# A change to a kernel

A Trainium2 kernel in Tile. Each change is traced through the code before it is run; then its result is given, and at the end why.

## The inputs

From the reference program:

~~~python
D_MODEL = 1024
BATCH = 1
SEQ = 2048
DEPTH = 1
DEC_BATCH = 8
DEC_SEQ = 8
PAST_LEN = 16384
PAGE_SIZE = 128
MIX_WIDTH = D_MODEL
RET_HEADS = 4
RET_DK = (MIX_WIDTH // 2) // RET_HEADS
RET_DV = RET_DK
RET_W = RET_HEADS * RET_DK
HG_HEADS = 4
HG_DK = (MIX_WIDTH - RET_W) // HG_HEADS
HG_DV = HG_DK
HG_W = HG_HEADS * HG_DK
IN_COLS = 4 * RET_W + 4 * HG_W
D_FF = 4 * D_MODEL
CHUNK = 64
ROPE_BASE = 10000.0
NORM_EPS = 1e-6
kernel_name = "retnet_hgrn2_parallel_heads_step"
_drawn_inputs = setup_inputs
def setup_inputs(seed: int = 0) -> dict:
    key = jax.random.key(seed)
    ks = jax.random.split(key, 16)
    f32 = jnp.float32
    nrm = lambda k, shape, s: jax.random.normal(k, shape, f32) * s
    return {
        "x_prompt": nrm(ks[0], (BATCH, SEQ, D_MODEL), 1.0),
        "x_sample": nrm(ks[1], (DEC_BATCH, DEC_SEQ, D_MODEL), 1.0),
        "state_ret": nrm(ks[2], (DEPTH, DEC_BATCH, RET_HEADS, RET_DK, RET_DV), 0.3),
        "state_hgrn": nrm(ks[3], (DEPTH, DEC_BATCH, HG_HEADS, HG_DK, HG_DV), 0.3),
        "norm_mix_w": 1.0 + nrm(ks[4], (DEPTH, D_MODEL), 0.02),
        "w_in": nrm(ks[5], (DEPTH, D_MODEL, IN_COLS), D_MODEL ** -0.5),
        "ret_norm_w": 1.0 + nrm(ks[6], (DEPTH, RET_DV), 0.02),
        "hgrn_norm_w": 1.0 + nrm(ks[7], (DEPTH, HG_DV), 0.02),
        "lb_logits": nrm(ks[8], (DEPTH + 1, HG_W), 0.5),
        "w_out": nrm(ks[9], (DEPTH, MIX_WIDTH, D_MODEL), MIX_WIDTH ** -0.5),
        "norm_ffn_w": 1.0 + nrm(ks[10], (DEPTH, D_MODEL), 0.02),
        "w_up": nrm(ks[11], (DEPTH, D_MODEL, D_FF), D_MODEL ** -0.5),
        "w_down": nrm(ks[12], (DEPTH, D_FF, D_MODEL), D_FF ** -0.5),
        "final_norm_w": 1.0 + nrm(ks[13], (D_MODEL,), 0.02),
    }
def setup_inputs(seed=0):
    import zlib
    import numpy as np
    out = dict(_drawn_inputs(seed))
    spreads = {}
    factors = {'ret_norm_w': 6.779, 'hgrn_norm_w': 6.822, 'norm_ffn_w': 3.486, 'final_norm_w': 2.737}
    for name, (base, spread) in spreads.items():
        noise = np.random.default_rng([zlib.crc32(name.encode()), seed]).standard_normal(out[name].shape)
        drawn = base * np.exp(spread * noise) if base else spread * noise
        out[name] = __import__('jax').numpy.asarray(drawn.astype(out[name].dtype))
    for name, factor in factors.items():
        out[name] = (out[name] * factor).astype(out[name].dtype)
    return out
~~~

## The kernel

This version passes the check below. Parts that the changes do not touch are left out, as marked.

~~~python
from collections import deque
from contextlib import ExitStack
import numpy as np
import concourse.bass as bass
from concourse import mybir
F32 = mybir.dt.float32
F32R = mybir.dt.float32r
U8 = mybir.dt.uint8
AF = mybir.ActivationFunctionType
ALU = mybir.AluOpType
P = 128
D = 1024
KB = D // P
# ... lines 14 to 16 left out
NS = NSEQ * SLEN
PAST = 16384
H = 4
DK = 128
FF = 4096
EPS = 1e-6
C = 128
SLAB = 768
NSLAB = 52
LEVELS = (64, 32, 16, 8, 4, 2)
NLV = len(LEVELS) + 2
GAM = [1.0 - 2.0 ** (-5.0 - h) for h in range(H)]
GROUPS = ((NS, 0, 640), (0, 640, 640), (0, 1280, 768))
NT = NS + SEQ
WT = 1024
N_IN, N_OUT, N_UP, N_DN = 32, 8, 32, 32
W_OUT0 = N_IN
W_UP0 = W_OUT0 + N_OUT
W_DN0 = W_UP0 + N_UP
NW = W_DN0 + N_DN
C_ID = 0
C_RM = C_ID + P
C_RS = C_RM + H * P
C_GQ = C_RS + H * P
C_GS = C_GQ + H * P
C_KS = C_GS + H * NS
C_KSS = C_KS + H
C_SM = C_KSS + H
NCONST = C_SM + NSEQ
V_MIX, V_FFN, V_FIN, V_RN, V_HN, V_LB = 0, 8, 16, 24, 25, 26
NVEC = V_LB + 2 * H
def constants():
# ... lines 49 to 53 left out
    same = (s // SLEN == t // SLEN) & (s < NS) & (t < NS)
    for h, g in enumerate(GAM):
        dec = np.where(s <= t, g ** np.maximum(t - s, 0), 0.0) * sc
        c[:, C_RM + h * P:C_RM + (h + 1) * P] = dec
        c[:, C_RS + h * P:C_RS + (h + 1) * P] = np.where(same, dec, 0.0)
# ... lines 59 to 74 left out
    cs = np.zeros((P, 2, NT), np.float32)
# ... lines 76 to 85 left out
def lay_out_weights(w_in, w_out, w_up, w_down):
# ... lines 87 to 89 left out
    for part, p in in_blocks():
# ... lines 91 to 98 left out
    wo = w_out.reshape(2, H, P, KB, P)
    for ps in (range(0, H - 1), range(H - 1, H)):
        bl = [wo[kind, p, :, n] for n in range(KB) for p in ps for kind in (1, 0)]
# ... lines 102 to 104 left out
    wu = w_up.reshape(KB, P, FF // P, P)
# ... lines 106 to 114 left out
class Kernel:
    def __init__(self, tc, I, O):
        self.tc, self.nc, self.I, self.O = tc, tc.nc, I, O
        self.sides = deque()
    def tick(self):
        while self.sides:
            try:
                next(self.sides[0])
                return
            except StopIteration:
                self.sides.popleft()
    def flush(self):
        while self.sides:
            for _ in self.sides.popleft():
                pass
    def get(self, dt=F32):
        return self.sl.tile([P, SLAB], dt, tag="slab", name="slab")
# ... lines 132 to 143 stand in the diff
            self.wts[j] = (hi, lo)
            self.w_next += 1
        return self.wts[i]
    def next_weight(self):
        i = self.w_use
        self.w_use += 1
        r = self.weight(i)
        self.wts.pop(i - 4, None)
        return r
    def take(self, n):
        out = []
        for _ in range(n):
            if not self.blocks:
                hi, lo = self.next_weight()
# ... lines 158 to 176 stand in the diff
        self.nc.vector.tensor_tensor(out=lo[:, :T], in0=src[:, :T], in1=hi.bitcast(F32)[:, :T], op=ALU.subtract)
    def v2(self, slab, g):
        return slab[:, :g.T].rearrange("p (h t) -> p h t", h=2)
    def rsqrt(self, out, src, scratch, eps):
        self.nc.scalar.activation(scratch, src, AF.Ln, bias=eps)
        self.nc.scalar.activation(out, scratch, AF.Exp, scale=-0.5)
    def sigmoid(self, out, src):
        self.nc.scalar.activation(out, src, AF.Sigmoid)
        with self.tc.high_priority():
            self.tc.keep_in_program_order(self.nc.scalar.preload_act_table_set("natural_log_exp_and_others"))
    def mm(self, cols=512):
        return self.pm.tile([P, 512], F32, tag="mm", name="mm")[:, :cols]
    def build(self):
        nc, tc, I = self.nc, self.tc, self.I
        with ExitStack() as ctx:
# ... lines 192 to 197 stand in the diff
            self.w_next = self.w_use = 0
# ... lines 199 to 210 stand in the diff
            self.ones_d = cp.tile([P, P], F32, name="ones_d")
            self.ones_h = cp.tile([P, P], F32, name="ones_h")
            nc.vector.memset(self.ones_d, 1.0 / D)
            nc.vector.memset(self.ones_h, 1.0 / DK)
            eps = cp.tile([P, 2], F32, name="eps")
            nc.vector.memset(eps[:, 0:1], EPS)
            nc.vector.memset(eps[:, 1:2], EPS * DK)
            self.eps, self.eps_h = eps[:, 0:1], eps[:, 1:2]
            self.con, self.vec, self.msk = con, vec, msk
            self.ident = con[:, C_ID:C_ID + P]
            gs = []
            off = 0
            for ns, p0, n in GROUPS:
                g = type("G", (), {})()
                g.ns, g.p0, g.n, g.T, g.off = ns, p0, n, ns + n, off
                off += g.T
                nch = n // C
                first = nch // 2
# ... lines 229 to 236 stand in the diff
                nc.scalar.dma_start(t[:, :4 * P], I["msk"][:, i * P:(i + 4) * P])
                nc.gpsimd.tensor_copy(msk[:, i:i + 4], t[:, :4 * P].rearrange("p (m t) -> p m t", t=P))
            self.reset = cp.tile([P, P + NS], F32, name="reset")
            nc.gpsimd.memset(self.reset, 1.0)
            nc.gpsimd.memset(self.reset[:, P:].rearrange("p (c t) -> p c t", t=SLEN)[:, :, 0:1], 0.0)
            self.S = cp.tile([P, 2 * H, P], F32, name="S")
            self.AT = [cp.tile([P, 3, P], F32, name=f"AT{i}") for i in range(2)]
            for a in self.AT:
# ... lines 245 to 248 left out
            for i, g in enumerate(gs):
                if i:
                    self.sides.append(self.finish(gs[i - 1]))
                self.mix(g)
                self.out_proj(g)
# ... lines 254 to 261 stand in the diff
        t = cp.tile([P, 6, H], F32, name="lbt")
        self.lb = cp.tile([P, H], F32, name="lb")
        self.a1 = cp.tile([P, H], F32, name="a1")
        self.na1 = cp.tile([P, H], F32, name="na1")
        mx, e0, e1, sm = t[:, 0], t[:, 1], t[:, 2], t[:, 3]
        nc.vector.tensor_tensor(out=mx, in0=l0, in1=l1, op=ALU.max)
        nc.vector.tensor_tensor(out=t[:, 4], in0=l0, in1=mx, op=ALU.subtract)
        nc.vector.tensor_tensor(out=t[:, 5], in0=l1, in1=mx, op=ALU.subtract)
        nc.scalar.activation(t[:, 1:3], t[:, 4:6], AF.Exp)
        nc.vector.tensor_tensor(out=sm, in0=e0, in1=e1, op=ALU.add)
        nc.vector.reciprocal(sm, sm)
        nc.vector.tensor_tensor(out=self.lb, in0=e0, in1=sm, op=ALU.mult)
        nc.vector.tensor_scalar(out=self.a1, in0=self.lb, scalar1=-1.0, scalar2=1.0, op0=ALU.mult, op1=ALU.add)
        nc.vector.tensor_scalar(out=self.na1, in0=self.a1, scalar1=-1.0, scalar2=None, op0=ALU.mult)
    def x_block(self, g, kb):
        s = self.get()
        o = KB * g.off + kb * g.T
        self.nc.sync.dma_start(s[:, :g.T], self.I["x"][:, o:o + g.T])
        return s
    def mean_sq(self, g, sq_sum):
        T2 = g.T // 2
        out = []
        for hf in range(2):
            ps = self.mm(T2)
            self.nc.tensor.matmul(ps, self.ones_d, sq_sum[:, hf * T2:(hf + 1) * T2], start=True, stop=True)
            out.append(ps)
        return out
    def add_square(self, g, acc, src):
        nc, T = self.nc, g.T
        t = self.get()
        nc.scalar.activation(t[:, :T], src[:, :T], AF.Square)
        if acc is None:
            return t
        nc.gpsimd.tensor_tensor(out=acc[:, :T], in0=acc[:, :T], in1=t[:, :T], op=ALU.add)
        return acc
# ... lines 297 to 334 stand in the diff
            if prev is not None:
                self.gates(g, prev)
            self.project(g, p, b)
            self.flush()
            self.sides.append(self.mixer(g, p, b))
            prev = b
# ... lines 341 to 368 stand in the diff
            xs, q = self.get(), self.get()
            nc.scalar.copy(self.v2(xs, g)[0:64], pj[64:128])
            nc.scalar.copy(self.v2(xs, g)[64:128], pj[0:64])
            nc.vector.tensor_tensor(out=self.v2(q, g), in0=pj, in1=self.v2(g.cos, g), op=ALU.mult)
            nc.gpsimd.tensor_tensor(out=xs[:, :T], in0=xs[:, :T], in1=g.sin[:, :T], op=ALU.mult)
            nc.vector.tensor_tensor(out=q[:, :T], in0=q[:, :T], in1=xs[:, :T], op=ALU.add)
# ... lines 375 to 383 stand in the diff
                for kb in range(KB):
                    hh, hl = g.h[kb]
                    cols = slice((kb % 4) * 256, (kb % 4 + 1) * 256)
                    wh, wl = w[kb // 4][0][:, cols], w[kb // 4][1][:, cols]
# ... lines 388 to 400 stand in the diff
        for i in range(2):
            s = self.get()
            self.nc.sync.dma_start(s[:, :512].rearrange("p (s v) -> p s v", v=P),
                                   src[4 * i:4 * i + 4, h].rearrange("s d v -> d s v"))
            out.append(s)
        return out
    def sample_queries(self, g, q):
        for i in range(2):
            z = g.qm[i][:, 32 * i:32 * i + 4 * 136].rearrange("p (s r) -> p s r", r=136)[:, :, 0:SLEN]
            self.nc.gpsimd.tensor_copy(z, q[:, 32 * i:32 * i + 32].rearrange("p (s r) -> p s r", r=SLEN))
    def sample_out(self, g, po, v, AT, s0):
        nc = self.nc
        nc.tensor.matmul(po[:, 0:P], v, AT, start=True, stop=False)
        for i in range(2):
            for s in range(4):
                nc.tensor.matmul(po[:, 0:P], s0[i][:, s * P:(s + 1) * P], g.qm[i][:, s * P:(s + 1) * P],
                                 start=False, stop=i == 1 and s == 3)
    def sample_update(self, v, kt, s0, which, h, decay):
        nc = self.nc
        dst = self.O["ret_s"] if which == 0 else self.O["hg_s"]
        for i in range(2):
            vm = self.get()
            v3 = vm[:, :512].rearrange("p (s v) -> p s v", v=P)
            m = self.con[:, C_SM + 4 * i:C_SM + 4 * i + 4]
            nc.vector.tensor_tensor(out=v3, in0=v.unsqueeze(1).to_broadcast([P, 4, P]),
                                    in1=m.unsqueeze(2).to_broadcast([P, 4, P]), op=ALU.mult)
            ps = self.mm()
            nc.tensor.matmul(ps, kt, vm[:, :512], start=True, stop=True)
            st = s0[i][:, :512]
            st3 = st.rearrange("p (s v) -> p s v", v=P)
            if which == 0:
                nc.vector.scalar_tensor_tensor(out=st, in0=st, scalar=decay, in1=ps, op0=ALU.mult, op1=ALU.add)
            else:
                nc.gpsimd.tensor_tensor(out=st3, in0=st3, in1=decay[:, 4 * i:4 * i + 4].unsqueeze(2).to_broadcast([P, 4, P]), op=ALU.mult)
                nc.vector.tensor_tensor(out=st, in0=st, in1=ps, op=ALU.add)
            nc.sync.dma_start(dst[4 * i:4 * i + 4, h].rearrange("s d v -> d s v"), st3)
    def transposes(self, src, cols, scale=None):
        nc = self.nc
        out = self.get()
        for i in range(0, len(cols), 3):
            part = cols[i:i + 3]
            ps = self.mm(len(part) * P)
            for j, c in enumerate(part):
                nc.tensor.transpose(ps[:, j * P:(j + 1) * P], src[:, c], self.ident)
            dst = out[:, i * P:(i + len(part)) * P]
            if scale is None:
# ... lines 447 to 452 stand in the diff
        return (0 if g.ns and seg[0] == 0 else a), g.ns + C * (seg[-1] + 1)
    def mixer(self, g, p, b):
        nc, T, n0 = self.nc, g.T, g.ns
        con, msk = self.con, self.msk
        n = g.n // C
        q, k, f = b["q"], b["k"], b["f"]
        rq, rk = b["rq"], b["rk"]
        cols = [slice(n0 + C * c, n0 + C * (c + 1)) for c in range(n)]
        lf, bb = self.get(), self.get()
        nc.scalar.activation(lf[:, :T], f[:, :T], AF.Ln)
        for c in cols:
            nc.vector.tensor_tensor_scan(out=bb[:, c], data0=self.reset[:, :C], data1=lf[:, c], initial=0.0,
                                         op0=ALU.mult, op1=ALU.add)
        if n0:
            nc.vector.tensor_tensor_scan(out=bb[:, :NS], data0=self.reset[:, P:], data1=lf[:, :NS], initial=0.0,
                                         op0=ALU.mult, op1=ALU.add)
        def blocks(x, w, a):
            return x[:, a:T].rearrange("p (n h m) -> p n h m", h=2, m=w)
        def level(w):
            a = 0 if w < SLEN else n0
            dd, qk = self.get(), self.get()
            nb = (T - a) // (2 * w)
            B4, D4, Q4 = blocks(bb, w, a), blocks(dd, w, a), blocks(qk, w, a)
            mid = B4[:, :, 0, w - 1:w].to_broadcast([P, nb, w])
            nc.gpsimd.tensor_tensor(out=D4[:, :, 0, :], in0=mid, in1=B4[:, :, 0, :], op=ALU.subtract)
            nc.gpsimd.tensor_tensor(out=D4[:, :, 1, :], in0=B4[:, :, 1, :], in1=mid, op=ALU.subtract)
            nc.scalar.activation(dd[:, a:T], dd[:, a:T], AF.Exp)
# ... lines 480 to 486 stand in the diff
                for j, c in enumerate(seg):
# ... lines 488 to 531 stand in the diff
            nc.gpsimd.tensor_tensor(out=kd[:, a:e].rearrange("p (n m) -> p n m", m=w),
                                    in0=b3[:, :, w - 1:w].to_broadcast([P, (e - a) // w, w]), in1=b3, op=ALU.subtract)
# ... lines 534 to 550 stand in the diff
        )
        o = [self.get(), self.get()]
        g.o[p] = o
        todo = []
        for i, seg in enumerate(g.segs):
            a, e = self.seg_cols(g, seg)
            po = [self.po.tile([P, 512], F32, tag="po", name="po") for _ in range(2)]
            if a == 0 and n0:
# ... lines 559 to 565 stand in the diff
                yield
                self.sample_out(g, po[1], b["vs"][1], self.ATs, s0)
                last = eb[:, :NS].rearrange("p (s j) -> p s j", j=SLEN)[:, :, SLEN - 1]
                self.sample_update(b["vs"][1], kts_h, s0, 1, p, last)
# ... lines 570 to 581 stand in the diff
                    psS = ps[:, hd * P:(hd + 1) * P]
                    if first:
                        nc.vector.tensor_copy(S, psS)
                    else:
                        dec = eb[:, cols[c].stop - 1:cols[c].stop] if hd else GAM[p] ** C
                        nc.vector.scalar_tensor_tensor(out=S, in0=S, scalar=dec, in1=psS, op0=ALU.mult, op1=ALU.add)
                for t in todo:
                    t()
                todo = []
                yield
# ... lines 592 to 599 stand in the diff
        sq, og = self.get(), self.get()
        nc.scalar.activation(sq[:, :n], po[:, :n], AF.Square)
        nc.vector.tensor_tensor(out=og[:, :n], in0=po[:, :n], in1=gate[:, a:e], op=ALU.mult)
        def rest():
            ps = self.mm(n)
            nc.tensor.matmul(ps, self.ones_h, sq[:, :n], start=True, stop=True)
# ... lines 606 to 621 stand in the diff
            pj = self.proj(g, self.take(2 * (H - 1)), acts)
            acc = self.get()
# ... lines 624 to 631 stand in the diff
            nc.vector.tensor_tensor(out=self.v2(acc, g), in0=pj, in1=self.v2(acc, g), op=ALU.add)
            wf = self.vec[:, V_FFN + n:V_FFN + n + 1]
# ... lines 634 to 650 stand in the diff
    def up(self, g):
        nc, T = self.nc, g.T
        u = []
        for _ in range(4):
            pj = self.proj(g, self.take(KB), g.h2)
            r, hi, lo = self.get(), self.getr(), self.getr()
            nc.scalar.activation(self.v2(r, g), pj, AF.Relu)
            nc.scalar.activation(hi[:, :T], r[:, :T], AF.Square)
            nc.vector.tensor_tensor(out=r[:, :T], in0=r[:, :T], in1=r[:, :T], op=ALU.mult)
# ... lines 660 to 674 stand in the diff
        for f in range(8):
            if f == 6 and nxt is not None:
                self.sides.append(self.norm_in(nxt))
# ... lines 678 to 707 stand in the diff
    from concourse.bass_utils import run_bass_kernel_spmd as _run
    a = {k: np.asarray(v) for k, v in inputs.items()}
    x = np.concatenate([a["x_sample"].reshape(NS, D), a["x_prompt"].reshape(SEQ, D)], 0)
    parts, off = [], 0
    for ns, p0, n in GROUPS:
        T = ns + n
        parts.append(x[off:off + T].T.reshape(KB, P, T).transpose(1, 0, 2).reshape(P, KB * T))
        off += T
    con, msk, cs = constants()
    col = lambda v: v.reshape(-1, P).T
    lbl = a["lb_logits"].reshape(2 * H, DK).T
    vec = np.concatenate([col(a["norm_mix_w"]), col(a["norm_ffn_w"]), col(a["final_norm_w"]),
                          col(a["ret_norm_w"]), col(a["hgrn_norm_w"]), lbl], 1)
    arrays = {
# ... lines 722 to 725 left out
        "vec": vec,
        "con": con,
        "msk": msk,
        "cs": cs,
    }
    arrays = {k: np.ascontiguousarray(v) for k, v in arrays.items()}
    outs = {
        "y": (P, KB * NT),
        "ret_p": (H, DK, DK),
        "hg_p": (H, DK, DK),
        "ret_so": (NSEQ, H, DK, DK),
# ... lines 737 to 739 left out
    I = {k: nc.dram_tensor(k, v.shape, mybir.dt.from_np(v.dtype), kind="ExternalInput").ap() for k, v in arrays.items()}
    O = {k: nc.dram_tensor(k, s, F32, kind="ExternalOutput").ap() for k, s in outs.items()}
# ... lines 742 to 746 left out
    rows, off = [], 0
    for ns, p0, n in GROUPS:
        T = ns + n
# ... lines 750 to 760 left out
~~~

## The check

Each version is built for the chip and then run in the instruction-level simulator with its race detector on. The run must end, and the outputs must be finite and agree with the reference within bounds. A version can fail by a data race, a semaphore race, a deadlock, NaN or inf, wrong values, a read of memory that it has not written, or a refusal by the build. The simulator fills memory that was never written with NaN and refuses most reads of bytes that still belong to an earlier tile. Tile gives a tile its slot at its first write; tiles of one tag take their slots in the order in which the code first writes them, while other ready work may be reordered; a deadlock over slots is found when the kernel is built.

## Change 1, to the kernel above

~~~diff
--- before.py
+++ after.py
@@ -132,12 +132,12 @@
     def getr(self):
         return self.get(F32R)
     def weight(self, i):
-        while self.w_next < min(i + 1 + self.ahead, len(GROUPS) * NW):
+        while self.w_next < min(i + 1 + self.ahead, len(self.stream)):
             j = self.w_next
             raw = self.wp.tile([P, WT], F32, tag="raw", name="raw", bufs=2)
             hi = self.wp.tile([P, WT], F32R, tag="hi", name="hi")
             lo = self.wp.tile([P, WT], F32R, tag="lo", name="lo")
-            self.nc.sync.dma_start(raw, self.I["w"][self.order[j % NW]])
+            self.nc.sync.dma_start(raw, self.I["w"][self.stream[j]])
             self.nc.scalar.copy(hi, raw)
             eng = self.nc.gpsimd if j % 4 else self.nc.vector
             eng.tensor_tensor(out=lo, in0=raw, in1=hi.bitcast(F32), op=ALU.subtract)
@@ -158,19 +158,17 @@
                 self.blocks.extend((hi[:, k * P:(k + 1) * P], lo[:, k * P:(k + 1) * P]) for k in range(WT // P))
             out.append(self.blocks.popleft())
         return out
-    def proj(self, g, blocks, acts):
+    def proj(self, g, blocks, acts, halves=(0, 1)):
         T2 = g.T // 2
         pj = self.pj.tile([P, 2, 512], F32, tag="pj", name="pj")
         n = len(blocks)
         for j, ((wh, wl), (ah, al)) in enumerate(zip(blocks, acts)):
             for q, (w, a) in enumerate(((wh, ah), (wh, al), (wl, ah))):
-                for hf in range(2):
+                for hf in halves:
                     self.nc.tensor.matmul(
                         pj[:, hf, :T2], w, a[:, hf * T2:(hf + 1) * T2],
                         start=j == 0 and q == 0, stop=j == n - 1 and q == 2)
-            if j < n - 1 and j % 3 == 2:
-                self.tick()
-        self.tick()
+            self.tick()
         return pj[:, :, :T2]
     def cut(self, src, hi, lo, T):
         self.nc.scalar.copy(hi[:, :T], src[:, :T])
@@ -192,6 +190,7 @@
             cp = ctx.enter_context(tc.tile_pool(name="cp", bufs=1))
             self.wp = ctx.enter_context(tc.tile_pool(name="wp", bufs=3))
             self.sl = ctx.enter_context(tc.tile_pool(name="sl", bufs=NSLAB))
+            self.small = ctx.enter_context(tc.tile_pool(name="small", bufs=2))
             self.pj = ctx.enter_context(tc.tile_pool(name="pj", bufs=2, space=bass.MemoryType.PSUM))
             self.pm = ctx.enter_context(tc.tile_pool(name="pm", bufs=2, space=bass.MemoryType.PSUM))
             self.po = ctx.enter_context(tc.tile_pool(name="po", bufs=2, space=bass.MemoryType.PSUM))
@@ -199,12 +198,13 @@
             self.ahead = 2
             self.wts = {}
             self.blocks = deque()
-            self.order = list(range(W_UP0))
+            order = list(range(W_UP0))
             up = [[W_UP0 + 4 * f + i for i in range(4)] for f in range(8)]
             dn = [[W_DN0 + 4 * f + i for i in range(4)] for f in range(8)]
-            self.order += up[0]
+            order += up[0]
             for f in range(8):
-                self.order += (up[f + 1] if f < 7 else []) + dn[f]
+                order += (up[f + 1] if f < 7 else []) + dn[f]
+            self.stream = order * len(GROUPS) + dn[7]
             con = cp.tile([P, NCONST], F32, name="con")
             vec = cp.tile([P, NVEC], F32, name="vec")
             msk = cp.tile([P, 2 * NLV, P], U8, name="msk")
@@ -229,8 +229,11 @@
                 g.segs = [list(range(first)), list(range(first, nch))]
                 gs.append(g)
             nc.scalar.dma_start(vec, I["vec"])
-            for _ in self.norm_in(gs[0]):
-                pass
+            first = self.norm_in(gs[0])
+            self.weight(0)
+            for _ in range(KB):
+                next(first)
+            self.sides.append(first)
             nc.scalar.dma_start(con, I["con"])
             for i in range(0, 2 * NLV, 4):
                 t = self.get()
@@ -254,8 +257,6 @@
                 self.ffn(g, gs[i + 1] if i + 1 < len(gs) else None)
             nc.sync.dma_start(self.O["ret_p"].rearrange("h d v -> d h v"), self.S[:, :H])
             nc.sync.dma_start(self.O["hg_p"].rearrange("h d v -> d h v"), self.S[:, H:])
-            for _ in self.finish(gs[-1]):
-                pass
     def lower_bounds(self, cp):
         nc = self.nc
         l0, l1 = self.vec[:, V_LB:V_LB + H], self.vec[:, V_LB + H:V_LB + 2 * H]
@@ -297,38 +298,46 @@
     def norm_in(self, g):
         nc, T, T2 = self.nc, g.T, g.T // 2
         acc = None
+        g.h = []
         for kb in range(KB):
-            x = self.x_block(g, kb)
+            x, hi, lo = self.x_block(g, kb), self.getr(), self.getr()
+            w = self.vec[:, V_MIX + kb:V_MIX + kb + 1]
+            nc.scalar.activation(hi[:, :T], x[:, :T], AF.Copy, scale=w)
+            nc.vector.scalar_tensor_tensor(out=lo[:, :T], in0=x[:, :T], scalar=w, in1=hi.bitcast(F32)[:, :T],
+                                           op0=ALU.mult, op1=ALU.subtract)
             acc = self.add_square(g, acc, x)
-            yield
-        for _ in range(3):
+            g.h.append((hi, lo))
+            yield
+        cs = self.I["cs"].rearrange("p (a t) -> p a t", a=2)
+        g.cos, g.sin = self.get(), self.get()
+        nc.sync.dma_start(g.cos[:, :T], cs[:, 0, g.off:g.off + T])
+        nc.sync.dma_start(g.sin[:, :T], cs[:, 1, g.off:g.off + T])
+        for _ in range(4):
             yield
         rs, ln = self.get(), self.get()
         for hf, ps in enumerate(self.mean_sq(g, acc)):
             sl = slice(hf * T2, (hf + 1) * T2)
             self.rsqrt(rs[:, sl], ps, ln[:, sl], self.eps)
-        g.h = []
-        for kb in range(KB):
-            x = self.x_block(g, kb)
-            t, hi, lo = self.get(), self.getr(), self.getr()
-            nc.vector.scalar_tensor_tensor(
-                out=t[:, :T], in0=x[:, :T], scalar=self.vec[:, V_MIX + kb:V_MIX + kb + 1], in1=rs[:, :T],
-                op0=ALU.mult, op1=ALU.mult)
-            self.cut(t, hi, lo, T)
-            g.h.append((hi, lo))
-            if kb % 2:
-                yield
+        g.rs = rs
+        yield
+        g.starts = ([0] if g.ns else []) + [g.ns + C * c for c in range(g.n // C)]
+        g.rt = self.small.tile([P, 2, 8], F32, tag="rt", name="rt")
+        for i in range(0, len(g.starts), 3):
+            part = g.starts[i:i + 3]
+            ps = self.mm(len(part) * P)
+            for j, c in enumerate(part):
+                nc.tensor.matmul(ps[:, j * P:(j + 1) * P], acc[:, c:c + C], self.ones_d, start=True, stop=True)
+            m = len(part)
+            self.rsqrt(g.rt[:, 0, i:i + m], ps.rearrange("p (c t) -> p c t", t=P)[:, :, 0], g.rt[:, 1, i:i + m], self.eps)
+        for t in (g.cos, g.sin):
+            nc.gpsimd.tensor_tensor(out=t[:, :T], in0=t[:, :T], in1=rs[:, :T], op=ALU.mult)
     def mix(self, g):
-        nc, T = self.nc, g.T
-        cs = self.I["cs"].rearrange("p (a t) -> p a t", a=2)
-        g.cos, g.sin = self.get(), self.get()
-        nc.sync.dma_start(g.cos[:, :T], cs[:, 0, g.off:g.off + T])
-        nc.sync.dma_start(g.sin[:, :T], cs[:, 1, g.off:g.off + T])
+        nc = self.nc
         if g.ns:
             g.qm = [self.get(), self.get()]
             for q in g.qm:
                 nc.gpsimd.memset(q, 0.0)
-        g.o = {}
+        g.o, g.oc = {}, {}
         prev = None
         for p in range(H):
             b = {}
@@ -341,28 +350,35 @@
         self.gates(g, prev)
     def block(self, g):
         return self.proj(g, self.take(KB), g.h)
+    def normed(self, g, pj):
+        z = self.get()
+        self.nc.vector.tensor_tensor(out=self.v2(z, g), in0=pj, in1=self.v2(g.rs, g), op=ALU.mult)
+        return z[:, :g.T]
     def gates(self, g, b):
         for key, col in (("gh", V_HN), ("gr", V_RN)):
-            pj = self.block(g)
+            z = self.normed(g, self.block(g))
             sg, q = self.get(), self.get()
-            self.sigmoid(self.v2(sg, g), pj)
-            self.nc.vector.scalar_tensor_tensor(out=self.v2(q, g), in0=pj, scalar=self.vec[:, col:col + 1], in1=self.v2(sg, g),
+            self.sigmoid(sg[:, :g.T], z)
+            self.nc.vector.scalar_tensor_tensor(out=q[:, :g.T], in0=z, scalar=self.vec[:, col:col + 1], in1=sg[:, :g.T],
                                                 op0=ALU.mult, op1=ALU.mult)
             b[key] = q
     def project(self, g, p, b):
         nc, T = self.nc, g.T
         pj = self.block(g)
-        sg, f, k = self.get(), self.get(), self.get()
-        self.sigmoid(self.v2(sg, g), pj)
-        nc.vector.tensor_scalar(out=f[:, :T], in0=sg[:, :T], scalar1=self.a1[:, p:p + 1], scalar2=self.lb[:, p:p + 1],
+        if p == 0 and g.p0 == 0:
+            self.flush()
+        sg = self.normed(g, pj)
+        f, k = self.get(), self.get()
+        self.sigmoid(sg, sg)
+        nc.vector.tensor_scalar(out=f[:, :T], in0=sg, scalar1=self.a1[:, p:p + 1], scalar2=self.lb[:, p:p + 1],
                                 op0=ALU.mult, op1=ALU.add)
-        nc.gpsimd.tensor_scalar(out=k[:, :T], in0=sg[:, :T], scalar1=self.na1[:, p:p + 1], scalar2=self.a1[:, p:p + 1],
+        nc.gpsimd.tensor_scalar(out=k[:, :T], in0=sg, scalar1=self.na1[:, p:p + 1], scalar2=self.a1[:, p:p + 1],
                                 op0=ALU.mult, op1=ALU.add)
         b["f"], b["k"] = f, k
-        pj = self.block(g)
+        z = self.normed(g, self.block(g))
         sg, q = self.get(), self.get()
-        self.sigmoid(self.v2(sg, g), pj)
-        nc.vector.tensor_tensor(out=self.v2(q, g), in0=pj, in1=self.v2(sg, g), op=ALU.mult)
+        self.sigmoid(sg[:, :T], z)
+        nc.gpsimd.tensor_tensor(out=q[:, :T], in0=z, in1=sg[:, :T], op=ALU.mult)
         b["q"] = q
         for key in ("rq", "rk"):
             pj = self.block(g)
@@ -375,9 +391,8 @@
             b[key] = q
         w = [self.next_weight(), self.next_weight()]
         b["vs"], b["vc"] = None, []
-        starts = ([0] if g.ns else []) + [g.ns + C * c for c in range(g.n // C)]
-        for i0 in range(0, len(starts), 3):
-            part = starts[i0:i0 + 3]
+        for i0 in range(0, len(g.starts), SLAB // 256):
+            part = g.starts[i0:i0 + SLAB // 256]
             pj = self.pj.tile([P, 2, 512], F32, tag="pj", name="pjv").rearrange("p a b -> p (a b)")
             v = self.get()
             for i, s in enumerate(part):
@@ -388,13 +403,16 @@
                     for q, (a, ww) in enumerate(((hh, wh), (hh, wl), (hl, wh))):
                         nc.tensor.matmul(pj[:, i * 256:(i + 1) * 256], a[:, s:s + C], ww,
                                          start=kb == 0 and q == 0, stop=kb == KB - 1 and q == 2)
-                self.tick()
+                    if kb % 4 == 3:
+                        self.tick()
                 pair = (v[:, i * 256:i * 256 + P], v[:, i * 256 + P:(i + 1) * 256])
                 if g.ns and s == 0:
                     b["vs"] = pair
                 else:
                     b["vc"].append(pair)
-            nc.scalar.copy(v[:, :256 * len(part)], pj[:, :256 * len(part)])
+            for i in range(len(part)):
+                cc = slice(i * 256, (i + 1) * 256)
+                nc.scalar.activation(v[:, cc], pj[:, cc], AF.Copy, scale=g.rt[:, 0, i0 + i:i0 + i + 1])
     def sample_states(self, which, h):
         out = []
         src = self.I["ret_s"] if which == 0 else self.I["hg_s"]
@@ -447,6 +465,7 @@
                 nc.scalar.copy(dst, ps)
             else:
                 nc.scalar.activation(dst, ps, AF.Copy, scale=scale)
+            yield
         return [out[:, i * P:(i + 1) * P] for i in range(len(cols))]
     def seg_cols(self, g, seg):
         a = g.ns + C * seg[0]
@@ -480,7 +499,7 @@
             nc.vector.tensor_tensor(out=Q4[:, :, 0, :], in0=D4[:, :, 0, :], in1=blocks(k, w, a)[:, :, 0, :], op=ALU.mult)
             nc.vector.tensor_tensor(out=Q4[:, :, 1, :], in0=D4[:, :, 1, :], in1=blocks(q, w, a)[:, :, 1, :], op=ALU.mult)
             return qk
-        def scores(i, lhs, rhs):
+        def kept(i, lhs, rhs):
             for seg, at in zip(g.segs, self.AT):
                 m = len(seg)
                 ps = self.mm(m * P)
@@ -488,44 +507,68 @@
                     nc.tensor.matmul(ps[:, j * P:(j + 1) * P], lhs[:, cols[c]], rhs[:, cols[c]], start=True, stop=True)
                 nc.vector.copy_predicated(at[:, :m], msk[:, i].unsqueeze(1).to_broadcast([P, m, P]),
                                           ps.rearrange("p (c t) -> p c t", t=P))
+                yield
             if n0 and (i >= len(LEVELS) or LEVELS[i] < SLEN):
                 ps = self.mm(P)
                 nc.tensor.matmul(ps, lhs[:, :P], rhs[:, :P], start=True, stop=True)
                 nc.vector.copy_predicated(self.ATs, msk[:, NLV + i], ps)
+                yield
+        def corners(w, qk):
+            nb = P // (2 * w)
+            for seg, at in zip(g.segs, self.AT):
+                m = len(seg)
+                ps = self.mm(m * nb * w)
+                for j, c in enumerate(seg):
+                    for r in range(nb):
+                        s0 = cols[c].start + 2 * w * r
+                        nc.tensor.matmul(ps[0:w, (r * m + j) * w:(r * m + j + 1) * w], qk[:, s0:s0 + w], qk[:, s0 + w:s0 + 2 * w],
+                                         start=True, stop=True)
+                for r in range(nb):
+                    nc.scalar.copy(at[2 * w * r:2 * w * r + w, :m, 2 * w * r + w:2 * w * (r + 1)],
+                                   ps[0:w, r * m * w:(r + 1) * m * w].rearrange("p (c t) -> p c t", t=w))
+                yield
+        def ret_scores():
+            for seg in g.segs:
+                m, c0 = len(seg), seg[0] * P
+                ps = self.mm(m * P)
+                for j, c in enumerate(seg):
+                    nc.tensor.matmul(ps[:, j * P:(j + 1) * P], rk[:, cols[c]], rq[:, cols[c]], start=True, stop=True)
+                nc.vector.tensor_tensor(out=atr[:, c0:c0 + m * P].rearrange("p (c t) -> p c t", t=P), in0=ps.rearrange("p (c t) -> p c t", t=P),
+                                        in1=con[:, C_RM + p * P:C_RM + (p + 1) * P].unsqueeze(1).to_broadcast([P, m, P]), op=ALU.mult)
+                yield
+            if n0:
+                ps = self.mm(P)
+                nc.tensor.matmul(ps, rk[:, :P], rq[:, :P], start=True, stop=True)
+                nc.vector.tensor_tensor(out=ats, in0=ps, in1=con[:, C_RS + p * P:C_RS + (p + 1) * P], op=ALU.mult)
+                yield
         qk = {0: level(LEVELS[0])}
         yield
-        scores(NLV - 1, k, q)
+        atr = self.get()
+        ats = self.get()[:, :P] if n0 else None
+        yield from ret_scores()
         qk[1] = level(LEVELS[1])
+        yield
+        yield from kept(NLV - 1, k, q)
         nc.gpsimd.tensor_tensor(out=f[:, :T], in0=f[:, :T], in1=q[:, :T], op=ALU.mult)
-        yield
-        scores(0, qk[0], qk[0])
         qk[2] = level(LEVELS[2])
         yield
-        atr = self.get()
-        for seg in g.segs:
-            m, c0 = len(seg), seg[0] * P
-            ps = self.mm(m * P)
-            for j, c in enumerate(seg):
-                nc.tensor.matmul(ps[:, j * P:(j + 1) * P], rk[:, cols[c]], rq[:, cols[c]], start=True, stop=True)
-            nc.vector.tensor_tensor(out=atr[:, c0:c0 + m * P].rearrange("p (c t) -> p c t", t=P), in0=ps.rearrange("p (c t) -> p c t", t=P),
-                                    in1=con[:, C_RM + p * P:C_RM + (p + 1) * P].unsqueeze(1).to_broadcast([P, m, P]), op=ALU.mult)
-        if n0:
-            ps = self.mm(P)
-            nc.tensor.matmul(ps, rk[:, :P], rq[:, :P], start=True, stop=True)
-            nc.vector.tensor_tensor(out=atr[:, n * P:(n + 1) * P], in0=ps, in1=con[:, C_RS + p * P:C_RS + (p + 1) * P], op=ALU.mult)
-        for i in range(3, len(LEVELS)):
-            qk[i] = level(LEVELS[i])
-            yield
-            scores(i - 2, qk[i - 2], qk[i - 2])
-        ktr = self.transposes(rk, cols, con[:, C_KS + p:C_KS + p + 1])
-        if n0:
-            kts_r = self.transposes(rk, [slice(0, P)], con[:, C_KSS + p:C_KSS + p + 1])[0]
+        yield from corners(LEVELS[0], qk[0])
+        qk[3] = level(LEVELS[3])
+        yield
+        yield from corners(LEVELS[1], qk[1])
+        qk[4] = level(LEVELS[4])
         nc.gpsimd.tensor_tensor(out=rq[:, n0:T].rearrange("p (c t) -> p c t", t=C), in0=rq[:, n0:T].rearrange("p (c t) -> p c t", t=C),
                                 in1=con[:, C_GQ + p * P:C_GQ + (p + 1) * P].unsqueeze(1).to_broadcast([P, n, C]), op=ALU.mult)
         if n0:
             nc.gpsimd.tensor_tensor(out=rq[:, :NS], in0=rq[:, :NS], in1=con[:, C_GS + p * NS:C_GS + (p + 1) * NS], op=ALU.mult)
         yield
-        scores(len(LEVELS) - 2, qk[len(LEVELS) - 2], qk[len(LEVELS) - 2])
+        ktr = yield from self.transposes(rk, cols, con[:, C_KS + p:C_KS + p + 1])
+        if n0:
+            kts_r = (yield from self.transposes(rk, [slice(0, P)], con[:, C_KSS + p:C_KSS + p + 1]))[0]
+        yield from kept(2, qk[2], qk[2])
+        qk[5] = level(LEVELS[5])
+        yield
+        yield from kept(3, qk[3], qk[3])
         eb, kd = self.get(), self.get()
         for a, e, w in ((n0, T, C),) + (((0, n0, SLEN),) if n0 else ()):
             b3 = bb[:, a:e].rearrange("p (n m) -> p n m", m=w)
@@ -534,17 +577,14 @@
         nc.scalar.activation(kd[:, :T], kd[:, :T], AF.Exp)
         nc.vector.tensor_tensor(out=kd[:, :T], in0=kd[:, :T], in1=k[:, :T], op=ALU.mult)
         nc.scalar.activation(eb[:, :T], bb[:, :T], AF.Exp)
-        yield
-        i = len(LEVELS) - 1
-        scores(i, qk[i], qk[i])
         nc.gpsimd.tensor_tensor(out=q[:, :T], in0=q[:, :T], in1=eb[:, :T], op=ALU.mult)
         yield
-        scores(NLV - 2, k, f)
-        yield
-        kth = self.transposes(kd, cols)
+        yield from kept(NLV - 2, k, f)
+        yield from kept(4, qk[4], qk[4])
+        kth = yield from self.transposes(kd, cols)
         if n0:
-            kts_h = self.transposes(kd, [slice(0, P)])[0]
-        yield
+            kts_h = (yield from self.transposes(kd, [slice(0, P)]))[0]
+        yield from kept(5, qk[5], qk[5])
         heads = (
             (0, self.S[:, p], rq, ktr, lambda i, c: atr[:, c * P:(c + 1) * P]),
             (1, self.S[:, H + p], q, kth, lambda i, c: self.AT[i][:, c - g.segs[i][0]]),
@@ -559,7 +599,7 @@
                 s0 = self.sample_states(0, p)
                 self.sample_queries(g, rq)
                 yield
-                self.sample_out(g, po[0], b["vs"][0], atr[:, n * P:(n + 1) * P], s0)
+                self.sample_out(g, po[0], b["vs"][0], ats, s0)
                 self.sample_update(b["vs"][0], kts_r, s0, 0, p, GAM[p] ** SLEN)
                 s0 = self.sample_states(1, p)
                 self.sample_queries(g, q)
@@ -570,12 +610,13 @@
                 yield
             for c in seg:
                 first = g.p0 == 0 and c == 0
-                ps = self.mm(2 * P)
                 for hd, S, qd, kt, at in heads:
                     dst = po[hd][:, cols[c].start - a:cols[c].stop - a]
                     nc.tensor.matmul(dst, b["vc"][c][hd], at(i, c), start=True, stop=first)
                     if not first:
                         nc.tensor.matmul(dst, S, qd[:, cols[c]], start=False, stop=True)
+                yield
+                ps = self.mm(2 * P)
                 for hd, S, qd, kt, at in heads:
                     nc.tensor.matmul(ps[:, hd * P:(hd + 1) * P], kt[c], b["vc"][c][hd], start=True, stop=True)
                 for hd, S, qd, kt, at in heads:
@@ -592,8 +633,12 @@
             for hd in range(2):
                 todo.append(self.gate_norm(g, po[hd], a, e, b["gh" if hd else "gr"], self.eps_h if hd else self.eps, o[hd]))
         yield
+        yield
         for t in todo:
             t()
+            yield
+        if p == H - 1:
+            self.cut_heads(g, p)
     def gate_norm(self, g, po, a, e, gate, eps, o):
         nc = self.nc
         n = e - a
@@ -606,16 +651,17 @@
             self.rsqrt(sq[:, :n], ps, sq[:, :n], eps)
             nc.vector.tensor_tensor(out=o[:, a:e], in0=og[:, :n], in1=sq[:, :n], op=ALU.mult)
         return rest
+    def cut_heads(self, g, p):
+        g.oc[p] = []
+        for hd in (1, 0):
+            hi, lo = self.getr(), self.getr()
+            self.cut(g.o[p][hd], hi, lo, g.T)
+            g.oc[p].append((hi, lo))
     def out_proj(self, g):
         nc, T = self.nc, g.T
-        def cut_heads(p):
-            out = []
-            for hd in (1, 0):
-                hi, lo = self.getr(), self.getr()
-                self.cut(g.o[p][hd], hi, lo, T)
-                out.append((hi, lo))
-            return out
-        acts = [a for p in range(H - 1) for a in cut_heads(p)]
+        for p in range(H - 1):
+            self.cut_heads(g, p)
+        acts = [a for p in range(H - 1) for a in g.oc[p]]
         g.acc, g.h2 = [], []
         for n in range(KB):
             x = self.x_block(g, n)
@@ -624,8 +670,7 @@
             nc.vector.tensor_tensor(out=self.v2(acc, g), in0=pj, in1=self.v2(x, g), op=ALU.add)
             g.acc.append(acc)
         self.flush()
-        acts = cut_heads(H - 1)
-        g.ssum = None
+        acts = g.oc[H - 1]
         for n in range(KB):
             pj = self.proj(g, self.take(2), acts)
             acc, hi, lo = g.acc[n], self.getr(), self.getr()
@@ -634,17 +679,22 @@
             nc.scalar.activation(hi[:, :T], acc[:, :T], AF.Copy, scale=wf)
             nc.vector.scalar_tensor_tensor(out=lo[:, :T], in0=acc[:, :T], scalar=wf, in1=hi.bitcast(F32)[:, :T],
                                            op0=ALU.mult, op1=ALU.subtract)
-            g.ssum = self.add_square(g, g.ssum, acc)
             g.h2.append((hi, lo))
     def scale_residual(self, g):
         nc, T, T2 = self.nc, g.T, g.T // 2
-        yield
-        yield
+        ssum = None
+        for acc in g.acc:
+            ssum = self.add_square(g, ssum, acc)
+            yield
+            yield
+        for _ in range(4):
+            yield
         q = self.get()
-        for hf, ps in enumerate(self.mean_sq(g, g.ssum)):
+        for hf, ps in enumerate(self.mean_sq(g, ssum)):
             nc.vector.tensor_scalar(out=q[:, hf * T2:(hf + 1) * T2], in0=ps, scalar1=EPS, scalar2=None, op0=ALU.add)
         for acc in g.acc:
             nc.gpsimd.tensor_tensor(out=acc[:, :T], in0=acc[:, :T], in1=q[:, :T], op=ALU.mult)
+            yield
             yield
         g.r = self.get()
         nc.vector.reciprocal(g.r[:, :T], q[:, :T])
@@ -660,15 +710,16 @@
             nc.gpsimd.tensor_tensor(out=lo[:, :T], in0=r[:, :T], in1=hi.bitcast(F32)[:, :T], op=ALU.subtract)
             u.append((hi, lo))
         return u
-    def down(self, g, u):
+    def down(self, g, u, halves=(0, 1)):
         nc = self.nc
         for n2 in range(4):
             hi, lo = self.next_weight()
             for j in range(2):
                 cols = [slice(f * 256 + j * P, f * 256 + (j + 1) * P) for f in range(4)]
-                pj = self.proj(g, [(hi[:, c], lo[:, c]) for c in cols], u)
-                acc = g.acc[2 * n2 + j]
-                nc.vector.tensor_tensor(out=self.v2(acc, g), in0=pj, in1=self.v2(acc, g), op=ALU.add)
+                pj = self.proj(g, [(hi[:, c], lo[:, c]) for c in cols], u, halves)
+                acc = self.v2(g.acc[2 * n2 + j], g)
+                sl = slice(halves[0], halves[-1] + 1)
+                nc.vector.tensor_tensor(out=acc[:, sl], in0=pj[:, sl], in1=acc[:, sl], op=ALU.add)
     def ffn(self, g, nxt):
         self.sides.append(self.scale_residual(g))
         u = self.up(g)
@@ -678,30 +729,53 @@
             u2 = self.up(g) if f < 7 else None
             if f == 0:
                 self.flush()
-            self.down(g, u)
+            if f == 7 and nxt is None:
+                self.flush()
+                self.down(g, u, (0,))
+                self.sides.append(self.finish(g, (0,)))
+                self.down(g, u, (1,))
+                self.flush()
+                for _ in self.finish(g, (1,)):
+                    pass
+            else:
+                self.down(g, u)
             u = u2
         self.flush()
-    def finish(self, g):
-        nc, T, T2 = self.nc, g.T, g.T // 2
+    def finish(self, g, halves=(0, 1)):
+        nc, T2 = self.nc, g.T // 2
+        c0, c1 = halves[0] * T2, (halves[-1] + 1) * T2
+        one = len(halves) == 1
+        pss = [self.mm(T2)] if one else None
         ssum = None
-        for acc in g.acc:
-            ssum = self.add_square(g, ssum, acc)
-            yield
+        for n, acc in enumerate(g.acc):
+            t = self.get()
+            nc.scalar.activation(t[:, c0:c1], acc[:, c0:c1], AF.Square)
+            if one:
+                nc.tensor.matmul(pss[0], self.ones_d, t[:, c0:c1], start=n == 0, stop=n == KB - 1)
+            elif n:
+                nc.gpsimd.tensor_tensor(out=ssum[:, c0:c1], in0=ssum[:, c0:c1], in1=t[:, c0:c1], op=ALU.add)
+            else:
+                ssum = t
+            yield
+            if not one:
+                yield
         r2, t = self.get(), self.get()
-        nc.scalar.activation(r2[:, :T], g.r[:, :T], AF.Square)
-        yield
-        for hf, ps in enumerate(self.mean_sq(g, ssum)):
+        nc.scalar.activation(r2[:, c0:c1], g.r[:, c0:c1], AF.Square)
+        if not one:
+            for _ in range(4):
+                yield
+            pss = self.mean_sq(g, ssum)
+        for hf, ps in zip(halves, pss):
             sl = slice(hf * T2, (hf + 1) * T2)
             nc.vector.tensor_tensor(out=r2[:, sl], in0=ps, in1=r2[:, sl], op=ALU.mult)
             self.rsqrt(t[:, sl], r2[:, sl], r2[:, sl], self.eps)
-        nc.vector.tensor_tensor(out=t[:, :T], in0=t[:, :T], in1=g.r[:, :T], op=ALU.mult)
+        nc.vector.tensor_tensor(out=t[:, c0:c1], in0=t[:, c0:c1], in1=g.r[:, c0:c1], op=ALU.mult)
         for n, acc in enumerate(g.acc):
-            nc.vector.scalar_tensor_tensor(out=acc[:, :T], in0=acc[:, :T], scalar=self.vec[:, V_FIN + n:V_FIN + n + 1],
-                                           in1=t[:, :T], op0=ALU.mult, op1=ALU.mult)
-            o = KB * g.off + n * T
-            nc.sync.dma_start(self.O["y"][:, o:o + T], acc[:, :T])
-            if n % 2:
-                yield
+            nc.vector.scalar_tensor_tensor(out=acc[:, c0:c1], in0=acc[:, c0:c1], scalar=self.vec[:, V_FIN + n:V_FIN + n + 1],
+                                           in1=t[:, c0:c1], op0=ALU.mult, op1=ALU.mult)
+            o = KB * g.off + n * g.T
+            nc.sync.dma_start(self.O["y"][:, o + c0:o + c1], acc[:, c0:c1])
+            yield
 def kernel(**inputs):
     import concourse.bacc as _bacc
     import concourse.tile as _tile
~~~

### Trace

1. The hunks, in order.
- `weight`: bound and index come from `self.stream` instead of `order[j % NW]`.
- `proj`: gains `halves`, and `self.tick()` now runs inside the `j` loop.
- Pools: new `small` pool, tag `rt`, bufs=2. `stream = order * 3 + dn[7]`.
- `build`: eight steps of `norm_in(gs[0])`, then the rest goes to `sides`. The final `finish` moves into `ffn`.
- `norm_in`: hi/lo are cut from unnormalised x. `g.rs` and `g.rt` are made later, and cos/sin are scaled by rs.
- `normed`, `gates`, `project`, `v`: the norm is applied after the projection.
- `mixer`: `corners`, `kept`, `ret_scores`, a separate `ats`, more yields.
- `cut_heads`: moved. `ssum` moves into `scale_residual`.
- `down`, `ffn`, `finish`: work by halves.

2. Weights. `order` has 40+64 = 104 = NW entries, so `stream` has 312+4. The extra four serve the second `down(g, u, (1,))` with dn[7], which calls `next_weight()` four times. Indices 312 to 315 exist and match the last trip, so this closes.

3. Is `g.rs` written before `normed` reads it in group 0? Steps 1 to 8 run in `build`. The first `block` in `project` ticks 8 times: call 9 loads cos and sin, call 13 makes rs, call 14 makes rt and ends. The `flush()` for `p == 0 and g.p0 == 0` precedes `normed`. For `rt`, `acc[:, c:c+C]` is the stationary operand, so each output partition is a token and column 0 holds its mean; V is scaled by it per partition. Values agree.

4. Corners. For w=64, `ps[0:64]` goes to `at[0:64, :m, 64:128]`. For w=32 it goes to rows 0:32, columns 32:64, and rows 64:96, columns 96:128. Those are the s-lower, t-upper blocks of the two levels. `kept` covers levels 2 to 5 and the last two masks, and `ATs` gets levels 4 and 5 plus both extras. The width is at most 3*64 = 192 of 512. The `ScalarE` copy reads PSUM and writes SBUF, which the Trainium skill's "PSUM" page allows. `f` is multiplied by q only after its Ln, and `q` by eb only after `level(LEVELS[5])`.

5. Does the faster tick reach `b["gr"]` before `gates` sets it? `gates` gives 16 ticks. In a group without samples the mixer has passed 1+2+1+2+1+2+1+2+1 = 13 yields, then 2 in `transposes`, 2 in `kept(2)` and more before `gate_norm`. The key exists by then.

6. Space, in bytes per partition: slabs 52*3072 = 159744; weights (2+3+3)*4096 = 32768; con 7744, vec 160, msk 2048, ones 1024, eps 32, reset 768, S 4096, AT 3072, ATs about 512 (its line is left out), bounds about 192. The sum is about 212160. `rt` adds 2*64 = 128, giving 212288 against about 212,800. On the printed sizes it fits.

7. Slabs in mixing, group 0, p=3, around mixer call 38: h 16, rs/cos/sin 3, qm 2, old o 4, b of p=2 six, eb/ktr/kts/atr/ats/kth 7, new o 2, two s0 pairs 4, vm 2, new f/k/q 3. That is 49 of 52, so this phase is close but within the pool.

8. Slabs in `ffn` at f == 6, group 0. The code appends `norm_in(nxt)` and only then runs `u2 = self.up(g)`. Live at that point: `g.acc` 8; `g.h2` 16, read by all four projections of this `up`; `u` 8, read by `down` after it; `g.r` 1, read in `finish`. The base is 33. `getr` is `get(F32R)`, so hi and lo share tag "slab".

9. The first projection of that `up` has n = 8 blocks, and `self.tick()` runs after each one, so `norm_in` takes calls 1 to 8 there. Trip kb=0 writes x, hi, lo, t, where t becomes `acc`, leaving 33+3 = 36 once x is released. Trip kb=3 leaves 33+8+1 = 42. Trip kb=7 starts from 33+14+1 = 48 and writes x, hi, lo, t, reaching exactly 52. When x and t go back, 50 remain: the 33, sixteen `g.h` tiles for the next group, and `acc`.

10. After that projection `up` writes `r, hi, lo`: `r` takes slot 51, `hi` slot 52, and `lo` would be the 53rd. Who can free a slot?
- `r` is read by the subtraction that writes `lo`, so it stays; `hi` is read there and in `down`.
- `g.h2` needs all four projections done. The `pj` pool has two buffers. Projection 2 can fill the second, and projection 3 can reuse the first once its Relu has run. Projection 4 needs Relu 2, whose output is the next `r`, a slab behind `lo` in tag order.
- `acc` is read by `mean_sq` and the `rt` matmuls. The two `mean_sq` tiles fill `pm` and are read by Ln into `ln`, a slab behind `lo`, so the `rt` matmuls get no `pm` tile.
- `u` is freed by `down`, whose `pj` tiles come after projection 4.
- `g.acc` and `g.r` are read in `finish`, and `g.h` in the next `mix`, both later.

No holder can leave, and reordering does not help because first writes of one tag keep code order.

11. Was this true before the diff? The old `proj` ticked 3 times for 8 blocks, 12 times over the `up`. The first eight calls made only x and t, and one hi/lo pair at most existed by call 12. With 33 + 8 for `u2` and a few temporaries, that stayed under 52. The new tick rate and the early cut together make the excess, with `NSLAB = 52` unchanged.

12. The remaining places. In `finish` with one half, the `pss` group stays open in its own `mm` tile while `down` works in `pj` banks, so no zero region is shared. `down` on half 0 and then half 1 touches disjoint columns of `acc`. Neither place adds a finding.

13. The finding in steps 8 to 10 depends on counts and tag order, not on timing, and would be met at the build while slots are assigned in the first group's feed-forward. Nothing else suspected survived. The forecast is a slot deadlock: slab 53 of 52 at `lo` in `up`, f == 6.

Verdict before the run: it deadlocks (chance of passing: 5 in 100).

### Result

The version deadlocked.

~~~text
DeadlockException: Deadlock detected!
Tile slab_7587 (needed by I-7591, InstTensorTensor from kernel.py::710) is waiting for a slot of tag 'slab' (without tag= or offset=, a tile's tag is its name) of pool 'sl' (bufs=52); all of that tag's slots are held by slab_3604, slab_3680, slab_3753, slab_3864, slab_3958, slab_4032, slab_4092, slab_4133, slab_4154, slab_4155, slab_4172, slab_4173, slab_4190, slab_4191, slab_4208, slab_4209, slab_4232, slab_4233, slab_4250, slab_4251, slab_4268, slab_4269, slab_4286, slab_4287, slab_4614, slab_7035, slab_7036, slab_7097, slab_7098, slab_7159, slab_7160, slab_7221, slab_7222, slab_7474, slab_7 [cut]
Tile mm_7650 (needed by I-7651, InstMatmult from kernel.py::329) is waiting for a slot of tag 'mm' (without tag= or offset=, a tile's tag is its name) of pool 'pm' (bufs=2); all of that tag's slots are held by mm_7635, mm_7637.
Tile pj_7750 (needed by I-7751, InstMatmult from kernel.py::168) is waiting for a slot of tag 'pj' (without tag= or offset=, a tile's tag is its name) of pool 'pj' (bufs=2); all of that tag's slots are held by pj_7598, pj_7688.
Tile hi_7807 (needed by I-7810, InstTensorCopy from kernel.py::141) is waiting for a slot of tag 'hi' (without tag= or offset=, a tile's tag is its name) of pool 'wp' (bufs=3); all of that tag's slots are held by hi_7593, hi_7683, hi_7745.
Tile raw_7922 (needed by I-7925, InstDMACopy from kernel.py::140) is waiting for a slot of tag 'raw' (without tag= or offset=, a tile's tag is its name) of pool 'wp' (bufs=2); all of that tag's slots are held by raw_7806, raw_7864.
If the tiles on a line above must be live at the same time, raise bufs= for their tag or give some of them another tag.
  line 817, in kernel: with _tile.TileContext(nc) as tc:
~~~

## Trying a fix

Steps 8 to 10 found it: slab_7587, needed at kernel.py::710, is `lo` in `up`, tag bufs=52; mm_7650 (329) is the `rt` matmul tile behind both `mean_sq` tiles, pj_7750 the fourth projection's. `norm_in(nxt)` must start after the last `up` releases `g.h2`.

~~~diff
--- before.py
+++ after.py
@@ -725,7 +725,7 @@
         u = self.up(g)
         for f in range(8):
+            u2 = self.up(g) if f < 7 else None
             if f == 6 and nxt is not None:
                 self.sides.append(self.norm_in(nxt))
-            u2 = self.up(g) if f < 7 else None
             if f == 0:
                 self.flush()
~~~

After the last `up`, `g.h2` needs no later slab to leave. The base is `g.acc` 8, `u` and `u2` 16 and `g.r` 1, or 25; the next group's 16 hi/lo, `acc` and at most six others reach 48 of 52. `down` at f == 6 gives 32 ticks against about 14 calls. Later mixing lacks the sample slabs, so a hidden second fault, perhaps in the last group's halves, is the main risk. Chance of passing: 85 in 100.

The patched version passed the check.

The run confirms that starting `norm_in(nxt)` after the last `up` removes the deadlock; the patched version was not run on a chip. It cures the fault for the check, giving up the overlap of `norm_in` with that `up`; it still runs beside `down`. "must start after the last `up` releases `g.h2`" is too strong: the patch only queues it behind that `up` in code order and waits for no release. No other place needs mending.

## Why change 1 failed

A tile of one tag cannot be written ahead of an earlier one of that tag, and a holder leaves only after its last use, read or write. A side is therefore safe beside `up` only while its kept tiles leave room for what `up` still has to write before a holder can leave. Before the change three ticks per eight blocks, and hi and lo cut only after the mean, kept all but two hi/lo pairs of `g.h` out of that window.

On a chip. The build stops while the instructions are being ordered, so no program exists and nothing reaches a chip.

The trace in hindsight. Steps 8 to 10 decided it, and step 10 also foresaw the `pj` and `pm` waits.

Step 11 is false in "one hi/lo pair at most existed by call 12". In the old `norm_in`, calls 9 to 11 stop at the three bare yields. Call 12 makes `rs` and runs kb=0 and kb=1 before `if kb % 2:` yields, so two pairs exist. Its conclusion stands: the kernel before the change passes the check.

Step 7 picked one moment rather than proving a peak, and step 6 used a size for `ATs` from a left-out line. The patched version leaves the lines of steps 3 to 5 as they were and passed with them, which bears out that the values agree within the bounds.

To carry over. When a change makes a side generator advance more often, or keep tiles from an earlier step, recount the live tiles of the shared tag at each place where the generator can advance. Include the tiles that the main code must still write before any holder can be released.
